# A change to a kernel

A Trainium2 kernel in Tile. Each change is traced through the code before it is run; then its result is given, and at the end why.

## The inputs

From the reference program:

~~~python
D_MODEL = 1024
BATCH = 1
SEQ = 2048
DEPTH = 1
CHUNK = 64
D_MIX = D_MODEL
EPS = 1e-6
NEG = -1e30
ATT_HEAD_DIM = 64
D_ATT = D_MIX // 4
ATT_HEADS = D_ATT // ATT_HEAD_DIM
ATT_LEFT_CHUNKS = 8
ATT_BAND = (ATT_LEFT_CHUNKS + 1) * CHUNK
MAX_REL = 128
N_REL = 2 * MAX_REL + 1
D_ML = D_MIX // 2
ML_HEADS = 4
ML_HEAD_DIM = D_ML // ML_HEADS
ML_CONV = 4
D_CONV = D_MIX - D_ATT - D_ML
CONV_WIDTH = 31
IN_SIZES = (D_ATT, D_ATT, D_ATT, D_ATT,
            D_ML, D_ML, D_ML, D_ML, D_ML,
            ML_HEADS, ML_HEADS,
            D_CONV, D_CONV, D_CONV)
D_IN = 4 * D_ATT + 5 * D_ML + 2 * ML_HEADS + 3 * D_CONV
kernel_name = "hybrid_chunk_attn_mlstm_conformer_conv"
_first_inputs = setup_inputs
_narrow_inputs = setup_inputs
~~~

The reference program's inputs, by name, type and shape:

~~~text
x: float32 [1, 2048, 1024]
norm_g: float32 [1, 1024]
w_in: float32 [1, 1024, 4360]
att_q_g: float32 [1, 64]
att_k_g: float32 [1, 64]
att_rel_bias: float32 [1, 4, 257]
ml_qk_conv_w: float32 [1, 4, 1024]
ml_qk_conv_b: float32 [1, 1024]
ml_b_i: float32 [1, 4]
ml_b_f: float32 [1, 4]
ml_out_g: float32 [1, 512]
cv_dw_w: float32 [1, 31, 256]
cv_dw_b: float32 [1, 256]
cv_ln_g: float32 [1, 256]
cv_ln_b: float32 [1, 256]
w_out: float32 [1, 1024, 1024]
~~~

## The kernel

This version passes the check below. Parts that the changes do not touch are left out, as marked.

~~~python
import collections
from contextlib import ExitStack
import concourse.bass as bass
import concourse.tile as tile
from concourse import mybir
from concourse.masks import make_identity
from concourse._compat import with_exitstack
F32 = mybir.dt.float32
F32R = mybir.dt.float32r
AF = mybir.ActivationFunctionType
ALU = mybir.AluOpType
AX = mybir.AxisListType
P = 128
S = 2048
D = 1024
TQ = 512
NQ = S // TQ
NB = TQ // P
KT = D // P
CS = 0.25 * 128.0 ** -0.5
# ... lines 21 to 31 stand in the diff
PLAN = ([("kv", TM, 8)] + [(f"c{a}{j}", CM, 2) for j in range(2) for a in "ba"]
# ... lines 33 to 42 stand in the diff
for _n, _k, _c in PLAN:
    PIECES[_n] = list(range(_at, _at + _c))
    _at += _c
NPIECE = _at
GATED = set(PIECES["qg"])
def order_of(q):
    return [f"out{i}" for i in range(8)] if q == NQ else (LATER if q else FIRST) + TAIL
LOG = None
@with_exitstack
def kernel_body(ctx: ExitStack, tc: tile.TileContext, x, xT, wp, wq, norm_g, qg, kg, bias, far,
                       mcw, mcb, gb, ml_g, cvw, cvb, ln_g, ln_b, out):
    nc = tc.nc
    PE, V, A, G = nc.tensor, nc.vector, nc.scalar, nc.gpsimd
    free = {"V": 0.0, "A": 0.0, "G": 0.0, "D": 0.0}
    wrote, read, grain = {}, {}, {}
    class Pool:
        def __init__(self, name, bufs, space=None):
            self.bufs, self.rings = bufs, {}
            self.pool = ctx.enter_context(tc.tile_pool(name=name, bufs=bufs, **({"space": space} if space else {})))
        def old(self, tag, bufs=None):
            ring = self.rings.get(tag, [])
            bufs = bufs or self.bufs
            return max([v for k, v in ends[ring[-bufs]].items()] + [0.0]) if len(ring) >= bufs else 0.0
        def tile(self, shape, dt, name, tag, bufs=None, cut=None, **k):
            t = self.pool.tile(shape, dt, name=name, tag=tag, **({"bufs": bufs} if bufs else {}), **k)
            n = t.tensor.name
            ends[n] = {"old": self.old(tag, bufs)}
            wrote[n, -1] = ends[n]["old"]
            if cut:
                grain[n] = cut
            self.rings.setdefault(tag, []).append(n)
            return t
    ends = collections.defaultdict(dict)
    const = Pool("const", 1)
    wpool = Pool("wpool", 2)
# ... lines 78 to 80 left out
    sl = Pool("sl", 2)
    sm = Pool("sm", 3)
    ps_mm = Pool("ps_mm", 2, bass.MemoryType.PSUM)
    ps_s = Pool("ps_s", 1, bass.MemoryType.PSUM)
    ps_t = Pool("ps_t", 2, bass.MemoryType.PSUM)
    ps_o = Pool("ps_o", 1, bass.MemoryType.PSUM)
    def ctile(shape, name, dt=F32):
# ... lines 88 to 102 stand in the diff
    mhalf = ctile([P, 16], "mhalf")
    G.memset(mhalf, -0.5)
    gx = ctile([P, KT], "gx")
# ... lines 106 to 120 left out
        dma(out=gqk, in_=qg.partition_broadcast(P))
        dma(out=kg_t, in_=kg.partition_broadcast(P))
        V.scalar_tensor_tensor(out=gqk, in0=gqk, scalar=0.125, in1=kg_t, op0=ALU.mult, op1=ALU.mult)
        dma(out=cvw_t, in_=cvw)
        V.tensor_scalar_mul(cvw_t, cvw_t, 0.5)
        dma(out=cvb_t, in_=cvb)
        dma(out=bias_t, in_=bias.rearrange("h p k -> p h k"))
        dma(out=far_t, in_=far.partition_broadcast(P))
        G.memset(bias_t[0:64, :, 192:256], NEG)
        dma(out=gb_t, in_=gb.partition_broadcast(P))
        dma(out=mcw_t, in_=mcw)
        dma(out=mcb_t, in_=mcb)
        dma(out=mlg, in_=ml_g)
        V.tensor_scalar_mul(mlg, mlg, 0.5)
        dma(out=lng, in_=ln_g)
        dma(out=lnb, in_=ln_b)
# ... lines 137 to 154 left out
    clk = {"t": 0.0, "tap": 0.0}
# ... lines 156 to 168 left out
    def busy(*aps):
        return max([max(read.get(k, 0.0), wrote.get(k, 0.0)) for ap in aps for k in keys(ap)]
                   + [wrote.get((ap.tensor.name, -1), 0.0) for ap in aps] + [0.0])
# ... lines 172 to 186 left out
    class Engine:
        def __init__(self, eng, key):
            self.eng, self.key = eng, key
        def __getattr__(self, name):
            fn = getattr(self.eng, name)
            def call(*a, **k):
                i = fn(*a, **k)
                aps = [v for v in a if isap(v)]
                out_ = [k["out"]] if "out" in k else aps[:1]
                aps = aps if "out" in k else aps[1:]
                acc = [k["accum_out"]] if isap(k.get("accum_out")) else []
# ... lines 198 to 217 left out
    V, A, G = Engine(V, "V"), Engine(A, "A"), Engine(G, "G")
    def dma(out, in_):
        start = max(clk["t"], rdy(in_), busy(out), free["D"])
        free["D"] = start + 4 * size(out) * out.shape[0] / 330e3
        was_read(in_, free["D"] + 1.0)
        was_written(out, free["D"] + 2.2)
        nc.sync.dma_start(out=out, in_=in_)
# ... lines 225 to 244 left out
    def spawn(gen, wait=0.0):
        c = {"g": gen, "r": clk["t"] + wait, "done": False}
        chains.append(c)
        return c
    def step(c):
        try:
            d = next(c["g"])
            c["r"] = clk["t"] + d if isinstance(d, (int, float)) else rdy(*d)
        except StopIteration:
            c["done"] = True
            chains.remove(c)
    def pace():
        while taps and free["V"] <= clk["t"] and clk["t"] - clk["tap"] >= TAP:
            clk["tap"] = clk["t"]
            fn, i = taps.pop(0)
            fn(i)
    def tick():
        for c in list(chains):
            if not c["done"] and c["r"] <= clk["t"]:
                step(c)
# ... lines 265 to 270 stand in the diff
                    if not c["done"]:
                        step(c)
                pace()
            else:
                t = min([c["r"] for c in chains] + ([until] if until is not None else []))
                if taps and free["V"] < t:
                    t = min(t, max(free["V"], clk["tap"] + TAP) + 0.01)
                stall(max(t, clk["t"] + 0.01), what)
                pace()
    def need(*aps, what=""):
        t = max([rdy(*aps)] + [wrote.get((ap.tensor.name, -1), 0.0) for ap in aps])
        if t > clk["t"]:
            wait_for(lambda: clk["t"] >= t, what or aps[0].tensor.name, t)
# ... lines 284 to 299 left out
    seq = [i for q, u in order for i in PIECES[u]]
    fresh = [i not in seq[:j] for j, i in enumerate(seq)]
    kept = {}
    ready = {}
    st = {"raw": 0, "next": 0, "used": 0, "at": 0, "lag": 0}
    raws = {}
    late = []
    box = {}
    def cols(i):
        return 528 if i in GATED else 512
    ring = []
    def ring_free():
        return len(ring) < WB or ring[-WB]()
    def new_w(i, j):
        flat = wpool.tile([P, 1056], F32R, name=f"w_{i}", tag="w", bufs=WB)
# ... lines 315 to 331 stand in the diff
    def feeder():
        while st["next"] < len(seq):
            j = st["next"]
            i = seq[j]
            raw_fetch()
            while late and rdy(late[0][1]) <= clk["t"]:
                keep(*late.pop(0))
            if not ring_free():
                yield 0.1
            elif not fresh[j]:
# ... lines 342 to 345 left out
                dma(out=f(w), in_=f(kept[i]))
                ready[j] = w
                st["next"] += 1
            elif j not in raws or rdy(raws[j]) > clk["t"] or free["A"] > clk["t"] + 1.0:
                yield 0.1
            else:
                w = new_w(i, j)
                raw = raws.pop(j)
# ... lines 354 to 359 stand in the diff
    def spent(n=1):
        for _ in range(n):
            ready.pop(st["used"])
            st["used"] += 1
    def next_unit(name):
        q, u = order[st["at"]]
        assert u == name, (u, name)
        st["at"] += 1
        return u
    def piece(j):
        wait_for(lambda: j in ready, "piece")
        need(ready[j])
# ... lines 372 to 378 stand in the diff
        ps = ps_mm.tile([P, 512], F32, name=f"pmm_{u}", tag="mm")
# ... lines 380 to 387 stand in the diff
        n = 264 if gated else 512
        step_ = 2 if gated else 1
        j0 = st["used"]
        ps = ps_new(u)
        c = slice(b * P, (b + 1) * P)
        i = 0
        for k in range(KT):
            w = piece((st["used"] if b == NB - 1 else j0 + k // step_))
            w = w[:, :, (k % step_) * n:(k % step_ + 1) * n] if gated else w
            need(xt[:, :, k, c])
            for s_, m_ in PASS:
                mm(ps[:, 0:n], xt[:, s_, k, c], w[:, m_, :], i == 0, i == 3 * KT - 1)
# ... lines 400 to 404 left out
    def cm(xt, u, ks=None):
        next_unit(u)
        ps = ps_new(u)
        i = 0
        for k in range(KT):
            w = piece(st["used"]).rearrange("p a (k c) -> p a k c", k=4)
            if ks is not None:
                wait_for(lambda: k in ks, f"{u} k{k}")
            need(xt[:, :, k, :])
            for s_, m_ in PASS:
                mm(ps, w[:, s_, k % 4, :], xt[:, m_, k, :], i == 0, i == 3 * KT - 1)
                i += 1
                tick()
            if k % 4 == 3:
                spent()
        return ps
    def split_to(mt, k, src):
        A.copy(out=mt[:, 0, k, :], in_=src)
        yield (mt[:, 0, k, :],)
        V.tensor_tensor(out=mt[:, 1, k, :], in0=src, in1=f(mt[:, 0, k, :]), op=ALU.subtract)
    done = set()
    def x_first(xt):
        rs = sm.tile([P, NB], F32, name="xrs", tag="xrs", bufs=2)
        ss = sm.tile([P, 2 * NB], F32, name="xss", tag="xss", bufs=1)
        xs = [io.tile([P, D], F32, name="xs", tag="io", padded_shape=[P, 1056]) for _ in range(2)]
        big = io.tile([P, 2, D], F32, name="xbig", tag="og", bufs=1, cut=D)
        xs += [big[:, i, :] for i in range(2)]
        for b in range(NB):
# ... lines 433 to 439 stand in the diff
            t = xs[b]
            yield (t,)
# ... lines 442 to 454 stand in the diff
            for hk in range(2):
                yield from bank_wait()
                pt, pt_ = bank("pxt")
# ... lines 458 to 473 stand in the diff
            yield max(0.0, busy(big) - clk["t"])
            for i in range(2):
                dma(out=big[:, i, :], in_=x[q * TQ + (b + i) * P:q * TQ + (b + i + 1) * P, :])
            for i in range(2):
                t = big[:, i, :]
                while rdy(t) > clk["t"] or ps_s.old("s") > clk["t"]:
                    yield max(0.05, max(rdy(t), ps_s.old("s")) - clk["t"])
                dump = ps_s.tile([P, D], F32, name="pdump", tag="s")
                A.activation(out=dump, in_=t, func=AF.Square, accum_out=ss[:, b + i:b + i + 1])
        yield (ss,)
# ... lines 484 to 490 stand in the diff
        yield from bank_wait()
# ... lines 492 to 506 stand in the diff
                t = xk[k - 2]
                yield (t, rb)
                yield max(0.0, busy(xt[:, 0, k - 2, :]) - clk["t"])
# ... lines 510 to 544 stand in the diff
    def do_kv(q, xt):
        next_unit("kv")
        cs = []
        for b in range(NB):
# ... lines 549 to 558 stand in the diff
        yield from norm_heads(raw, "q")
# ... lines 560 to 583 stand in the diff
        pend = []
        items = []
        qc = None
        att = [spawn(scores(q, items, pend)), spawn(attend(q, pend, ao))]
# ... lines 588 to 593 stand in the diff
        qb = q * NB + b
        n = min(qb + 1, 5)
        r0 = (qb + 1 - n) % 8
# ... lines 597 to 604 left out
        pss = ps_s.tile([P, 1024], F32, name="pss", tag="s")
        o_ = off
        for (c_, w_) in pieces:
# ... lines 608 to 614 stand in the diff
        if n == 5:
            V.memset(pss[64:128, off:off + 64], NEG)
        if lo:
            nf = sm.tile([P, 1], F32, name="nf", tag="nf")
            V.tensor_tensor_reduce(out=pr[:, 0:lo], in0=pss[:, off:off + lo],
# ... lines 620 to 622 left out
        V.tensor_tensor_reduce(out=pr[:, lo:nk], in0=pss[:, off + lo:off + nk],
                               in1=bias_t[:, h, 256 - nk + lo:256],
                               scale=-1.0, scalar=first, op0=ALU.add, op1=ALU.min, accum_out=nm)
        return pr, nm, n, qb
    def scores(q, items, pend):
        for i in range(4 * NB):
            while not items or len(pend) >= DEPTH:
# ... lines 630 to 639 stand in the diff
            spawn(soft(entry, pr[:, 0:n * P], nm, li))
    def soft(entry, pr, nm, li):
        yield (nm, pr)
        A.activation(out=pr, in_=pr, func=AF.Exp, scale=-1.0, bias=nm, accum_out=li)
        yield (li, pr)
        V.reciprocal(out=li, in_=li)
        V.tensor_scalar(out=pr, in0=pr, scalar1=li, scalar2=None, op0=ALU.mult)
        entry["ok"] = True
    def attend(q, pend, ao):
        pair = []
        for i in range(4 * NB):
            while not pend or not pend[0]["ok"]:
                yield 0.15
            e = pend[0]
            pr, n, qb, b_, h_ = e["pr"], e["n"], e["qb"], e["b"], e["h"]
# ... lines 655 to 661 stand in the diff
                yield from bank_wait()
                pt, pt_ = bank("ptp")
                for t in range(a0, a1):
                    tp(pt[:, t - a0, :], pr[:, t * P:(t + 1) * P])
                if eng is A:
                    A.copy(out=pT[:, a0:a1, :], in_=pt[:, 0:a1 - a0, :])
                else:
# ... lines 669 to 674 stand in the diff
                for t in range(n):
                    for hh in range(2):
# ... lines 677 to 682 stand in the diff
    def do_v(q, xt, vt):
        next_unit("v")
        for b in range(NB):
            ps = tm(xt, "v", b)
            A.copy(out=vt[:, :, b, 0:128], in_=ps.rearrange("p (h c) -> p h c", h=4))
            ps_done(ps)
    def gates(q, gt, FR, dd, cols, dec):
        fr = gt[:, 4:8, :].rearrange("p h b -> p (h b)")
        z = sm.tile([P, 16], F32, name="gz_", tag="gz_", bufs=1)
        z2 = sm.tile([P, 16], F32, name="gz2", tag="gz2", bufs=1)
        pp = sm.tile([P, 16], F32, name="gpp", tag="gpp", bufs=1)
        V.tensor_scalar(out=z, in0=fr, scalar1=-1.0, scalar2=None, op0=ALU.mult)
        V.tensor_tensor(out=z, in0=z, in1=fr, op=ALU.min)
        A.activation(out=z, in_=z, func=AF.Exp)
        yield (z,)
        V.tensor_scalar(out=z2, in0=z, scalar1=2.0, scalar2=None, op0=ALU.add)
        V.reciprocal(out=z2, in_=z2)
        V.tensor_tensor(out=z, in0=z, in1=z2, op=ALU.mult)
        V.tensor_tensor(out=z2, in0=z, in1=z, op=ALU.mult)
        V.tensor_scalar(out=pp, in0=z2, scalar1=1.0 / 17, scalar2=None, op0=ALU.mult)
        for j in (15, 13, 11, 9, 7, 5, 3):
            V.scalar_tensor_tensor(out=pp, in0=pp, scalar=1.0 / j, in1=z2, op0=ALU.add, op1=ALU.mult)
        V.scalar_tensor_tensor(out=pp, in0=pp, scalar=1.0, in1=z, op0=ALU.add, op1=ALU.mult)
        V.tensor_scalar(out=z, in0=fr, scalar1=0.0, scalar2=None, op0=ALU.min)
# ... lines 707 to 717 stand in the diff
        V.tensor_tensor_scan(out=rb, data0=rf, data1=zrow, initial=0.0, op0=ALU.add, op1=ALU.add)
        V.tensor_tensor(out=rc, in0=rc, in1=rb, op=ALU.subtract)
        V.tensor_tensor_scan(out=rcm, data0=rc, data1=rc, initial=NEG, op0=ALU.max, op1=ALU.max)
        yield (rcm, rb)
        yield from bank_wait()
        pt, pt_ = bank("ptr")
        tp(pt[0:1, 0, 0:NR], rcm[:, 127:128], NR)
        tp(pt[0:1, 0, NR:2 * NR], rb[:, 127:128], NR)
        row = sm.tile([1, 5, NR], F32, name="row", tag="row", bufs=1)
        V.tensor_copy(out=row[:, 0:2, :], in_=pt[0:1, 0, 0:2 * NR].rearrange("p (a b) -> p a b", a=2))
# ... lines 728 to 735 left out
        V.tensor_copy(out=m0.rearrange("p (h b) -> p h b", h=4), in_=mst[:, :, 0:NB])
        nx = row[:, 4, :]
        V.tensor_tensor(out=nx, in0=row[:, 0, :], in1=m0, op=ALU.max)
        V.tensor_scalar(out=nx, in0=nx, scalar1=-1.0, scalar2=None, op0=ALU.mult)
        dr = row[:, 2, :]
        V.tensor_tensor(out=dr, in0=m0, in1=nx, op=ALU.add)
        A.activation(out=dr, in_=dr, func=AF.Exp)
        yield (row,)
        dma(out=dd, in_=dr)
        dma(out=dec, in_=dd[0, :].partition_broadcast(P))
        yield from bank_wait()
        pt, pt_ = bank("ptc")
        tp(pt[0:NR, 0, 0:1], m0, 1)
        tp(pt[0:NR, 0, 1:2], nx, 1)
# ... lines 750 to 756 stand in the diff
        A.activation(out=rf, in_=rc, func=AF.Exp, bias=col[:, 1:2])
        yield (R2,)
        dma(out=FR, in_=R2)
        V.tensor_tensor(out=rb, in0=R2[:, 0, :], in1=rb, op=ALU.subtract)
        A.activation(out=rb, in_=rb, func=AF.Exp)
        yield (R,)
        yield from bank_wait()
        pt, pt_ = bank("ptw")
        for i, r in enumerate((rc, rf, rb)):
# ... lines 766 to 771 stand in the diff
    def do_o(q, xt):
        next_unit("o")
        og = io.tile([P, NB, 512], F32, name="og", tag="og", bufs=1, cut=P)
        for b in range(NB):
            ps = tm(xt, "o", b)
            A.activation(out=og[:, b, :], in_=ps, func=AF.Tanh, scale=0.5)
            ps_done(ps)
# ... lines 779 to 788 stand in the diff
        for j in range(3):
            V.scalar_tensor_tensor(out=acc, in0=raw[:, j:j + 512], scalar=mcw_t[:, i, j:j + 1], in1=acc,
                                   op0=ALU.mult, op1=ALU.add)
        G.tensor_copy(out=mch[:, i, :], in_=raw[:, 512:515])
        yield (acc,)
# ... lines 794 to 806 stand in the diff
        yield (dt, cols)
        for b in range(NB):
            V.scalar_tensor_tensor(out=dt[:, b, :], in0=dt[:, b, :], scalar=cols[:, 0, h, b:b + 1],
# ... lines 810 to 816 stand in the diff
        yield (k2,)
        yield from bank_wait()
        pk, pk_ = bank("pk")
        for b in range(NB):
            tp(pk[:, b, :], k2[:, b * P:(b + 1) * P])
        V.tensor_tensor(out=kw, in0=pk, in1=cols[:, 1, h, :].unsqueeze(2).to_broadcast([P, NB, P]),
                        op=ALU.mult)
        shut(pk_)
        while "q2" not in hb or "og" not in box:
            yield 0.5
        q2 = hb["q2"]
        og = box["og"]
        yield (q2, dt, iw)
        yield from bank_wait()
        pS, pS_ = bank("pS")
        for b in range(NB):
            c = slice(b * P, (b + 1) * P)
            mm(pS[:, b, :], k2[:, c], q2[:, c], True, True)
        V.scalar_tensor_tensor(out=dt, in0=pS, scalar=CS, in1=dt, op0=ALU.mult, op1=ALU.mult)
# ... lines 836 to 842 stand in the diff
            c = slice(b * P, (b + 1) * P)
            vv = vt[:, h, b, :]
            yield (dt, iw, kw, cst[h])
            while ps_o.old("o") > clk["t"] or rdy(dt, iw, kw, cst[h]) > clk["t"]:
                yield max(0.05, max(ps_o.old("o"), rdy(dt, iw, kw, cst[h])) - clk["t"])
            pp = ps_o.tile([P, 2, 256], F32, name="pp", tag="o")
            pu, ph = pp[:, 0, :], pp[:, 1, :]
            mm(pu[:, 0:129], kw[:, b, :], vv, True, True)
            mm(ph[:, 0:129], dt[:, b, :], vv, True, False)
            mm(ph[:, 0:129], iw[:, c], cst[h], False, True)
            V.scalar_tensor_tensor(out=cst[h], in0=cst[h], scalar=dec[:, h * NB + b:h * NB + b + 1],
                                   in1=pu[:, 0:129], op0=ALU.mult, op1=ALU.add)
            rd = sm.tile([P, 1], F32, name="rd", tag="rd")
            em = cols[:, 2, h, b:b + 1]
            V.tensor_scalar(out=rd, in0=ph[:, 128:129], scalar1=-1.0, scalar2=em, op0=ALU.mult, op1=ALU.max)
            V.scalar_tensor_tensor(out=rd, in0=ph[:, 128:129], scalar=em, in1=rd, op0=ALU.max, op1=ALU.max)
            V.reciprocal(out=rd, in_=rd)
            hm = og[:, b, hs]
# ... lines 861 to 867 stand in the diff
        yield (rs,)
        for b in range(NB):
            A.activation(out=og[:, b, hs], in_=og[:, b, hs], func=AF.Copy, scale=rs[:, b:b + 1])
        hb["want"] = True
        while ("z", h) not in box:
            yield 0.3
        yield (og[:, :, hs],)
        yield from bank_wait()
        pt, pt_ = bank("pto")
        for b in range(NB):
            tp(pt[:, b, :], og[:, b, hs])
        gz = box.pop(("z", h))
        V.scalar_tensor_tensor(out=gz, in0=pt.rearrange("p a b -> p (a b)"), scalar=mlg[:, h:h + 1], in1=gz,
                               op0=ALU.mult, op1=ALU.mult)
        shut(pt_)
# ... lines 883 to 904 stand in the diff
        ua = io.tile([P, 1056], F32, name="cvu", tag="io", cut=544)
        u = ua[:, 0:544]
        acc = ua[:, 544:1056]
# ... lines 908 to 913 stand in the diff
            A.activation(out=acc, in_=u[:, CW - 1:CW + 511], func=AF.Identity, scale=cvw_t[:, j, CW - 1:CW],
                         bias=cvb_t[:, j:j + 1])
            yield (acc,)
            taps.extend([(tap, i) for i in range(CW - 1)])
            box["taps", j] = True
        def tap(i):
            V.scalar_tensor_tensor(out=acc, in0=u[:, i:i + 512], scalar=cvw_t[:, j, i:i + 1], in1=acc,
                                   op0=ALU.mult, op1=ALU.add)
        spawn(first())
        return acc, u
    def ln_chain(convs, mt):
        while taps or not box.get(("taps", 1)) or not box.get(("taps", 0)):
            yield 0.5
        box.pop(("taps", 0))
# ... lines 928 to 931 left out
        for b in range(NB):
            yield from bank_wait()
# ... lines 934 to 942 left out
            rs = sm.tile([P, 1], F32, name="brs", tag="brs")
# ... lines 944 to 948 left out
        for j in range(2):
            while ("cz", j) not in box:
                yield 0.3
            yield (y[0], y[1])
            yield from bank_wait()
# ... lines 954 to 958 left out
            A.activation(out=t, in_=pt, func=AF.Tanh, scale=lng[:, j:j + 1], bias=lnb[:, j:j + 1])
            A.activation(out=u, in_=pt, func=AF.Identity, scale=lng[:, j:j + 1], bias=lnb[:, j:j + 1])
# ... lines 961 to 972 stand in the diff
        ps_done(ps)
        box[key] = t
    def att_gate(g, ps, ao):
# ... lines 976 to 1000 stand in the diff
    init_state()
    xks = None
    lnc = None
    for q in range(NQ):
        convs, heads, att, kdeps, gc = [], [], [], [], None
# ... lines 1006 to 1012 stand in the diff
                kdeps = do_kv(q, xt)
            elif u[:2] == "cb":
                if lnc:
                    wait_for(lambda: lnc["done"])
                convs.append(do_conv(q, xt, int(u[2]), xks))
            elif u == "qg":
                gt = sm.tile([P, 8, NB], F32, name="gt", tag="gt", bufs=1)
                ao = io.tile([P, 2, TQ], F32, name="ao", tag="ao", bufs=1)
                att = do_qg(q, xt, gt, ao, kdeps)
                cols_ = sm.tile([P, 3, 4, NB], F32, name="cols", tag="cols", bufs=2)
                dec = sm.tile([P, 4 * NB], F32, name="dec", tag="dec", bufs=2)
                FR = dram.tile([4 * NB, 2, P], F32, name="fr", tag="fr", bufs=2)
                dd = dram.tile([1, 4 * NB], F32, name="dd", tag="dd", bufs=2)
                gc = spawn(gates(q, gt, FR, dd, cols_, dec))
            elif u == "v":
                vt = io.tile([P, 4, NB, 129], F32, name="vt", tag="vt", bufs=1)
                G.memset(vt.rearrange("p h b c -> p (h b) c")[:, :, 128:129], 1.0)
                do_v(q, xt, vt)
            elif u == "o":
# ... lines 1032 to 1037 stand in the diff
                if h == 0:
                    box["mT"] = (xtile(f"mT_{q}"), q, set())
                heads.append(do_head(q, xt, h, vt, gc, cols_, dec, FR, heads[-1] if heads else None))
                if h == 3:
                    lnc = spawn(ln_chain(convs, box["mT"]))
            elif u[0] == "z":
                hb = heads[int(u[1])]
                wait_for(lambda: "want" in hb, u)
                step(spawn(gate(cm(xt, u), "gz", ("z", int(u[1])))))
            elif u[:2] == "cz":
                step(spawn(gate(cm(xt, u), "cz", (u[:2], int(u[2])))))
            elif u[:2] == "az":
# ... lines 1050 to 1062 stand in the diff
def _columns():
    import numpy as np
    o = np.cumsum([0, 256, 256, 256, 256, 512, 512, 512, 512, 512, 4, 4, 256, 256, 256])
    aq, ak, av, az, mq, mk, mv, mo, mz, mi, mf, ca, cb, cz = (int(v) for v in o[:14])
    r = np.arange
    c = {"kv": r(ak, ak + 512), "qg": np.concatenate([r(aq, aq + 256), r(mi, mi + 8)]), "v": r(mv, mv + 512),
         "o": r(mo, mo + 512)}
    for h in range(4):
        for n, b in (("mk", mk), ("mq", mq), ("z", mz)):
            c[f"{n}{h}"] = r(b + P * h, b + P * h + P)
    for j in range(2):
        for n, b in (("cb", cb), ("ca", ca), ("cz", cz), ("az", az)):
            c[f"{n}{j}"] = r(b + P * j, b + P * j + P)
    return c
def kernel(**inputs):
# ... lines 1078 to 1087 left out
    wp = np.zeros((NPIECE, P, 512), np.float32)
    for n, kind, _ in PLAN:
        w = w_out[:, :, P * int(n[3:]):P * int(n[3:]) + P] if n.startswith("out") else w_in[:, :, sel[n]]
        if n == "qg":
            wq = w.reshape(4, 2, P, 264).transpose(0, 2, 1, 3).reshape(4, P, 528)
# ... lines 1093 to 1118 left out
    for name, a in arrays.items():
        a = np.ascontiguousarray(a)
        feed[f"in_{name}"] = a
        args.append(nc.dram_tensor(f"in_{name}", a.shape, _mybir.dt.from_np(a.dtype),
                                   kind="ExternalInput").ap())
    args.append(nc.dram_tensor("out_0", (D, S), F32, kind="ExternalOutput").ap())
# ... lines 1125 to 1128 left out
~~~

## The check

Each version is built for the chip and then run in the instruction-level simulator with its race detector on. The run must end, and the outputs must be finite and agree with the reference within bounds. A version can fail by a data race, a semaphore race, a deadlock, NaN or inf, wrong values, a read of memory that it has not written, or a refusal by the build. The simulator fills memory that was never written with NaN and refuses most reads of bytes that still belong to an earlier tile. Tile gives a tile its slot at its first write; tiles of one tag take their slots in the order in which the code first writes them, while other ready work may be reordered; a deadlock over slots is found when the kernel is built.

## Change 1, to the kernel above

~~~diff
--- before.py
+++ after.py
@@ -21,11 +21,11 @@
 EPS = 1e-6
 NEG = -1e30
 CW = 31
-WB = 12
-LAG = 5
-XB, HB, AB, MB = 5, 4, 2, 1
-PTB, QSB, PRB = 2, 1, 3
+WB = 10
+LAG = 4
 DEPTH = 3
+SLOTS = {"X": (5, 512), "W": (4, 528), "H": (5, 512), "A": (2, 512), "M": (1, 516), "Q": (1, 768), "B": (2, 256), "R": (3, 640),
+         "T": (2, 640)}
 TAP = 1.2
 SEM = 0.12
 TM, CM = "tm", "cm"
@@ -33,10 +33,10 @@
         + [("qg", TM, 4), ("v", TM, 8), ("o", TM, 8)]
         + [(f"{n}{h}", CM, 2) for n in ("mk", "mq", "z") for h in range(4)]
         + [(f"{n}{j}", CM, 2) for n in ("az", "cz") for j in range(2)] + [(f"out{i}", CM, 2) for i in range(8)])
-FIRST = ["kv", "cb0", "ca0", "cb1", "ca1", "qg", "v", "o"]
-LATER = ["out0", "out1", "out2", "cb0", "ca0", "out3", "kv", "out4", "cb1", "ca1", "qg", "out5", "v", "out6", "o",
-         "out7"]
-TAIL = ["mk0", "mq0", "mk1", "mq1", "z0", "mk2", "mq2", "z1", "mk3", "mq3", "z2", "az0", "az1", "z3", "cz0", "cz1"]
+FIRST = ["kv", "cb0", "ca0", "cb1", "ca1", "qg", "v", "mk0", "mq0", "o", "mk1", "mq1"]
+LATER = ["out0", "out1", "out2", "cb0", "ca0", "out3", "kv", "out4", "cb1", "ca1", "qg", "out5", "v", "mk0", "mq0", "o",
+         "out6", "mk1", "mq1", "out7"]
+TAIL = ["z0", "mk2", "mq2", "z1", "mk3", "mq3", "z2", "az0", "az1", "z3", "cz0", "cz1"]
 KIND = {n: k for n, k, _ in PLAN}
 PIECES = {}
 _at = 0
@@ -88,15 +88,35 @@
         return const.tile(shape, dt, name=name, tag=name)
     def f(ap):
         return ap.bitcast(F32)
-    def slot(name, n, dt=F32, tag="H"):
-        return sl.tile([P, n], dt, name=name, tag=tag, bufs={"X": XB, "H": HB, "A": AB, "M": MB}[tag],
-                       padded_shape=[P, 516 if tag == "M" else 512])
+    in_use = {t: [] for t in SLOTS}
+    def can(tag):
+        u = in_use[tag]
+        return len(u) < SLOTS[tag][0] or u[-SLOTS[tag][0]] is None
+    def slot(name, n, dt=F32, tag="X"):
+        assert can(tag), (name, tag)
+        bufs, words = SLOTS[tag]
+        t = sl.tile([P, n], dt, name=name, tag=tag, bufs=bufs, padded_shape=[P, words])
+        in_use[tag].append(t.tensor.name)
+        return t
+    def drop(*aps):
+        for ap in aps:
+            for u in in_use.values():
+                if ap.tensor.name in u:
+                    u[u.index(ap.tensor.name)] = None
+    def take(name, n, dt=F32, tag="X"):
+        while not can(tag):
+            yield 0.1
+        return slot(name, n, dt, tag)
+    def grab(name, n, dt=F32, tag="X"):
+        wait_for(lambda: can(tag), f"slot {name}")
+        return slot(name, n, dt, tag)
     def xtile(name):
         return xpool.tile([P, 2, KT, TQ], F32R, name=name, tag="xT", cut=TQ)
     ident_0 = slot("ident_0", P)
     make_identity(nc, ident_0)
     ident_r = ctile([P, P], "ident_r", F32R)
     V.tensor_copy(out=ident_r, in_=ident_0)
+    drop(ident_0)
     ident = f(ident_r)
     ones = ctile([P, P], "ones")
     G.memset(ones, 1.0)
@@ -265,6 +285,7 @@
         pace()
     def wait_for(cond, what="", until=None):
         while not cond():
+            assert clk["t"] < 4000.0, what
             run = [c for c in chains if c["r"] <= clk["t"]]
             if run:
                 for c in run:
@@ -315,17 +336,15 @@
         ring.append(lambda: j < st["used"] and (not fresh[j] or i in kept))
         return flat[:, 0:2 * cols(i)].rearrange("p (a c) -> p a c", a=2)
     def raw_fetch():
-        while st["raw"] < min(len(seq), st["next"] + st["lag"]) and ring_free():
+        while st["raw"] < min(len(seq), st["next"] + st["lag"]):
             j = st["raw"]
             if fresh[j]:
-                flat = wpool.tile([P, 1056], F32, name=f"rw_{j}", tag="w", bufs=WB, cut=528)
-                ring.append(lambda: st["next"] > j + 1)
-                for a in range(2):
-                    i = seq[j + a]
-                    raw = flat[:, a * 528:a * 528 + cols(i)]
-                    dma(out=raw, in_=wq[i - PIECES["qg"][0]] if i in GATED else wp[i])
-                    raws[j + a] = raw
-            st["raw"] += 2
+                if not can("W"):
+                    return
+                i = seq[j]
+                raws[j] = slot(f"rw_{j}", cols(i), tag="W")
+                dma(out=raws[j], in_=wq[i - PIECES["qg"][0]] if i in GATED else wp[i])
+            st["raw"] += 1
     def keep(i, w):
         kept[i] = dram.tile([P, 2, cols(i)], F32R, name=f"wk_{i}", tag=f"wk_{i}")
         dma(out=f(kept[i]), in_=f(w))
@@ -354,6 +373,7 @@
                 (V.tensor_copy if j < 8 and j % 2 else A.copy)(out=w[:, 0], in_=raw)
                 (V if j < 8 and j % 2 == 0 else G).tensor_tensor(out=w[:, 1], in0=raw, in1=f(w[:, 0]),
                                                                  op=ALU.subtract)
+                drop(raw)
                 ready[j] = w
                 late.append((i, w))
                 st["next"] += 1
@@ -372,7 +392,7 @@
         return ready[j]
     held = []
     def ps_new(u):
-        wait_for(lambda: len(held) < 2, f"evac before {u}")
+        wait_for(lambda: len(held) < 2 or held[-2] is None, f"evac before {u}")
         t = ps_mm.old("mm")
         if t > clk["t"]:
             wait_for(lambda: clk["t"] >= t, f"evac before {u}", t)
@@ -380,8 +400,7 @@
         held.append(ps.tensor.name)
         return ps
     def ps_done(ps):
-        assert held[0] == ps.tensor.name
-        held.pop(0)
+        held[held.index(ps.tensor.name)] = None
     PASS = ((0, 0), (0, 1), (1, 0))
     def tm(xt, u, b):
         gated = u == "qg"
@@ -433,7 +452,7 @@
             dma(out=xs[b], in_=x[b * P:(b + 1) * P, :])
             if b == 0:
                 dma(out=gx, in_=norm_g)
-            st["lag"] = (4, 6, 8, 8)[b]
+            st["lag"] = (2, 3, 4, 4)[b]
             raw_fetch()
         st["lag"] = LAG
         for b in range(NB):
@@ -442,13 +461,15 @@
             dump = ps_s.tile([P, D], F32, name="pdump", tag="s")
             A.activation(out=dump[:, 0:512], in_=t[:, 0:512], func=AF.Square, scale=1.0 / 32,
                          accum_out=ss[:, 2 * b:2 * b + 1])
-            V.scalar_tensor_tensor(out=slot("xsq", 512), in0=t[:, 512:D], scalar=1.0 / D, in1=t[:, 512:D],
+            sq = yield from take("xsq", 512)
+            drop(sq)
+            V.scalar_tensor_tensor(out=sq, in0=t[:, 512:D], scalar=1.0 / D, in1=t[:, 512:D],
                                    op0=ALU.mult, op1=ALU.mult, accum_out=ss[:, 2 * b + 1:2 * b + 2])
             G.tensor_scalar(out=rs[:, b:b + 1], in0=ss[:, 2 * b:2 * b + 1], scalar1=ss[:, 2 * b + 1:2 * b + 2],
                             scalar2=EPS, op0=ALU.add, op1=ALU.add)
             G.tensor_tensor(out=rs[:, b:b + 1], in0=rs[:, b:b + 1], in1=mhalf[:, 0:1], op=ALU.pow)
             yield (rs,)
-            dg = slot("dg", 512, tag="X")[:, 0:P]
+            dg = yield from take("dg", P)
             A.activation(out=dg, in_=ident, func=AF.Copy, scale=rs[:, b:b + 1])
             yield (dg,)
             c = slice(b * P, (b + 1) * P)
@@ -458,16 +479,21 @@
                 for k in range(4):
                     mm(pt[:, k, :], t[:, (4 * hk + k) * P:(4 * hk + k + 1) * P], dg, True, True)
                 ks = slice(4 * hk, 4 * hk + 4)
-                xb = slot("xb", 512, tag="X").rearrange("p (a b) -> p a b", a=4)
+                xb = (yield from take("xb", 512)).rearrange("p (a b) -> p a b", a=4)
                 V.tensor_tensor(out=xb, in0=pt, in1=gx[:, ks].unsqueeze(2).to_broadcast([P, 4, P]), op=ALU.mult)
                 shut(pt_)
                 A.copy(out=xt[:, 0, ks, c], in_=xb)
                 V.tensor_tensor(out=xt[:, 1, ks, c], in0=xb, in1=f(xt[:, 0, ks, c]), op=ALU.subtract)
+                drop(xb)
+            drop(dg)
             done.add((0, b))
             if b == 1:
                 yield 0.1
                 load_consts()
-    def x_stat(q, rs):
+    def x_stat(q, rs, heads):
+        while not all(hb["c"]["done"] for hb in heads):
+            yield 0.3
+        box.pop("og", None)
         ss = sm.tile([P, NB], F32, name="xss4", tag="xss4", bufs=1)
         big = io.tile([P, 2, D], F32, name="xbig", tag="og", bufs=1, cut=D)
         for b in range(0, NB, 2):
@@ -484,7 +510,7 @@
         rsqrt(rs, ss, 1.0 / D, EPS, NB)
         done.add(("rs", q))
     def x_next(q, xt, rs, lnc, ks):
-        dg = slot("dg", 512, tag="A").rearrange("p (a b) -> p a b", a=4)
+        dg = (yield from take("dg", 512, tag="A")).rearrange("p (a b) -> p a b", a=4)
         for i in range(NB):
             A.activation(out=dg[:, i, :], in_=ident, func=AF.Copy, scale=rs[:, i:i + 1])
         yield (dg,)
@@ -492,15 +518,14 @@
         pr, pr_ = bank("prs")
         for b in range(NB):
             mm(pr[:, b, :], ones, dg[:, b, :], True, True)
-        rb = slot("rb", 512, tag="A")
+        rb = yield from take("rb", 512, tag="A")
         A.copy(out=rb, in_=pr.rearrange("p a b -> p (a b)"))
         shut(pr_)
+        drop(dg)
         xk = []
         for k in range(KT + 2):
             if k < KT:
-                while k > 2 and not lnc["done"]:
-                    yield 0.2
-                xk.append(slot("xk", 512, tag="X"))
+                xk.append((yield from take("xk", 512)))
                 yield max(0.0, busy(xk[-1]) - clk["t"])
                 dma(out=xk[-1], in_=xT[k * P:(k + 1) * P, q * TQ:(q + 1) * TQ])
             if k > 1:
@@ -510,35 +535,40 @@
                 V.scalar_tensor_tensor(out=t, in0=t, scalar=gx[:, k - 2:k - 1], in1=rb, op0=ALU.mult, op1=ALU.mult)
                 yield (t,)
                 yield from split_to(xt, k - 2, t)
+                drop(t)
                 ks.add(k - 2)
+        drop(rb)
     def norm_heads(raw, name):
-        sq = slot(name + "s", 256, tag="X")
+        sq = yield from take(name + "s", 256)
         A.activation(out=sq, in_=raw, func=AF.Square)
         yield (sq,)
         ss = sm.tile([P, 4], F32, name=name + "ss", tag="ass")
         V.tensor_reduce(out=ss, in_=sq.rearrange("p (h d) -> p h d", d=64), axis=AX.X, op=ALU.add)
+        drop(sq)
         rs = sm.tile([P, 4], F32, name=name + "rs", tag="ars")
         rsqrt(rs, ss, 1.0 / 64, EPS, 4)
         yield (rs,)
         n3 = raw.rearrange("p (h d) -> p h d", d=64)
         V.tensor_tensor(out=n3, in0=n3, in1=rs.unsqueeze(2).to_broadcast([P, 4, 64]), op=ALU.mult)
     def k_chain(q, b, ps):
-        raw = sl.tile([P, 256], F32, name="kr", tag="qkr")
+        raw = yield from take("kr", 256, tag="B")
         A.copy(out=raw, in_=ps[:, 0:256])
         A.copy(out=vR[:, (q * NB + b) % 8, :], in_=ps[:, 256:512])
         ps_done(ps)
         yield from norm_heads(raw, "k")
         n3 = raw.rearrange("p (h d) -> p h d", d=64)
         yield (raw,)
-        stk = slot("kstk", 512, F32R, "X").rearrange("p (a b) -> p a b", a=4)
+        stk = (yield from take("kstk", 512, F32R)).rearrange("p (a b) -> p a b", a=4)
         A.copy(out=stk[:, :, 0:64], in_=n3)
         yield (stk,)
         V.tensor_tensor(out=stk[:, :, 64:128], in0=n3, in1=f(stk[:, :, 0:64]), op=ALU.subtract)
+        drop(raw)
         yield (stk,)
         yield from bank_wait()
         pt, pt_ = bank("ptk", F32R)
         for h in range(4):
             tp(pt[:, h, :], stk[:, h, :])
+        drop(stk)
         pos = (q * NB + b) % 8
         A.copy(out=kT[:, :, pos * P:(pos + 1) * P], in_=pt)
         shut(pt_)
@@ -549,10 +579,11 @@
             if not q:
                 wait_for(lambda: (q, b) in done, f"x{b}")
             cs.append(spawn(k_chain(q, b, tm(xt, "kv", b))))
+            step(cs[-1])
             tick()
         return cs
     def q_chain(q, b, ps, gt, items, deps):
-        raw = sl.tile([P, 256], F32, name="qr", tag="qkr")
+        raw = yield from take("qr", 256, tag="B")
         A.copy(out=raw, in_=ps[:, 0:256])
         V.tensor_tensor(out=gt[:, :, b], in0=ps[:, 256:264], in1=gb_t, op=ALU.add)
         ps_done(ps)
@@ -560,24 +591,26 @@
         n3 = raw.rearrange("p (h d) -> p h d", d=64)
         V.tensor_tensor(out=n3, in0=n3, in1=gqk.unsqueeze(1).to_broadcast([P, 4, 64]), op=ALU.mult)
         yield (raw,)
-        stk = sl.tile([P, 4, 192], F32R, name="qstk", tag="qstk", bufs=QSB)
+        stk = (yield from take("qstk", 768, F32R, "Q")).rearrange("p (a b) -> p a b", a=4)
         A.copy(out=stk[:, :, 0:64], in_=n3)
         yield (stk,)
         V.tensor_tensor(out=stk[:, :, 64:128], in0=n3, in1=f(stk[:, :, 0:64]), op=ALU.subtract)
         V.tensor_copy(out=stk[:, :, 128:192], in_=f(stk[:, :, 0:64]))
+        drop(raw)
         yield (stk,)
         while not all(c["done"] for c in deps) or len(items) > 5:
             yield 0.3
         qT = []
         for v_ in range(2):
+            t = (yield from take(f"qT{v_}", 512, F32R)).rearrange("p (a b) -> p a b", a=4)
             yield from bank_wait()
-            t = slot(f"qT{v_}", 512, F32R, "X").rearrange("p (a b) -> p a b", a=4)
             pt, pt_ = bank("ptq", F32R)
             for h in range(4):
                 tp(pt[:, h, :], stk[:, h, 64 * v_:64 * v_ + P])
             A.copy(out=t, in_=pt)
             shut(pt_)
             qT.append(t)
+        drop(stk)
         items.extend([(b, h, qT) for h in range(4)])
     def do_qg(q, xt, gt, ao, kdeps):
         next_unit("qg")
@@ -588,6 +621,7 @@
         for b in range(NB):
             ps = tm(xt, "qg", b)
             qc = spawn(q_chain(q, b, ps, gt, items, list(kdeps) + ([qc] if qc else [])))
+            step(qc)
             tick()
         return att
     def att_s(q, b, h, qT):
@@ -608,7 +642,7 @@
             for v_ in range(2):
                 mm(pss[:, o_:o_ + w_], qT[v_][:, h, :], kT[:, h, c_:c_ + w_], v_ == 0, v_ == 1)
             o_ += w_
-        pr = sl.tile([P, 640], F32, name="pr", tag="pr", bufs=PRB)
+        pr = slot("pr", 640, tag="R")
         nm = sm.tile([P, 1], F32, name="nm", tag="nm")
         lo = max(0, nk - 256)
         first = -NEG
@@ -630,10 +664,12 @@
                 yield 0.2
             b, h, qT = items[0]
             yield (qT[0], qT[1])
-            while ps_s.old("s") > clk["t"]:
+            while ps_s.old("s") > clk["t"] or not can("R"):
                 yield max(0.05, ps_s.old("s") - clk["t"])
             items.pop(0)
             pr, nm, n, qb = att_s(q, b, h, qT)
+            if h == 3:
+                drop(*qT)
             li = sm.tile([P, 1], F32, name="li", tag="li", bufs=4)
             entry = {"pr": pr, "n": n, "qb": qb, "b": b, "h": h, "ok": False}
             pend.append(entry)
@@ -655,7 +691,7 @@
             if h_ == 0:
                 po_ = ps_o.tile([P, 2, P], F32, name="po", tag="po")
             yield (pr,)
-            pT = sl.tile([P, 5, P], F32, name="pT", tag="pT", bufs=PTB)
+            pT = (yield from take("pT", 640, tag="T")).rearrange("p (a b) -> p a b", a=5)
             for (a0, a1, eng) in ((0, min(n, 3), A), (3, n, V)):
                 if a1 <= a0:
                     continue
@@ -669,6 +705,7 @@
                     V.tensor_copy(out=pT[:, a0:a1, :], in_=pt[:, 0:a1 - a0, :])
                 shut(pt_)
             pend.pop(0)
+            drop(pr)
             pair.append(pT)
             if h_ % 2:
                 yield (pair[0], pair[1])
@@ -677,6 +714,7 @@
                         c = (h_ - 1 + hh) * 64
                         mm(po_[64 * hh:64 * hh + 64, h_ // 2, :], vR[:, (qb + 1 - n + t) % 8, c:c + 64],
                            pair[hh][:, t, :], t == 0, t == n - 1, share=0.5)
+                drop(*pair)
                 pair.clear()
             if h_ == 3:
                 A.copy(out=ao[:, :, b_ * P:(b_ + 1) * P], in_=po_)
@@ -707,11 +745,13 @@
         V.scalar_tensor_tensor(out=fr, in0=pp, scalar=-2.0, in1=z, op0=ALU.mult, op1=ALU.add)
         NR = 4 * NB
         yield (fr,)
+        R_ = yield from take("R", 512)
+        R2_ = yield from take("R2", 256)
         yield from bank_wait()
         pt, pt_ = bank("ptg")
         tp(pt[0:NR, 0, :], gt[:, 0:4, :].rearrange("p h b -> p (h b)"))
         tp(pt[0:NR, 1, :], fr)
-        R = sm.tile([NR, 4, P], F32, name="R", tag="R", bufs=1)
+        R = R_[0:NR, :].rearrange("p (a b) -> p a b", a=4)
         V.tensor_copy(out=R[:, 0:2, :], in_=pt[0:NR, 0:2, :])
         shut(pt_)
         rc, rf, rb, rcm = (R[:, i, :] for i in range(4))
@@ -750,7 +790,7 @@
         col = sm.tile([NR, 2], F32, name="col", tag="col", bufs=1)
         V.tensor_copy(out=col, in_=pt[0:NR, 0, 0:2])
         shut(pt_)
-        R2 = sm.tile([NR, 2, P], F32, name="R2", tag="R2", bufs=1)
+        R2 = R2_[0:NR, :].rearrange("p (a b) -> p a b", a=2)
         V.tensor_scalar(out=R2[:, 0, :], in0=rcm, scalar1=col[:, 0:1], scalar2=-1.0,
                         op0=ALU.max, op1=ALU.mult)
         A.activation(out=R2[:, 1, :], in_=R2[:, 0, :], func=AF.Exp, bias=col[:, 0:1])
@@ -766,6 +806,7 @@
             tp(pt[:, 0, i * NR:(i + 1) * NR], r, NR)
         V.tensor_copy(out=cols, in_=pt[:, 0, 0:3 * NR].rearrange("p (a h b) -> p a h b", a=3, h=4))
         shut(pt_)
+        drop(R_, R2_)
     def plus_one(t):
         yield (t,)
         V.tensor_scalar(out=t, in0=t, scalar1=1.0, scalar2=None, op0=ALU.add)
@@ -779,10 +820,10 @@
             spawn(plus_one(og[:, b, :]))
         return og
     def conv_silu(ps, i, hb, key):
-        raw = slot("mraw", 516, tag="M")
+        raw = yield from take("mraw", 516, tag="M")
         G.tensor_copy(out=raw[:, 0:3], in_=mch[:, i, :])
         A.copy(out=raw[:, 3:515], in_=ps)
-        acc = slot("macc", 512, tag="A")
+        acc = yield from take("macc", 512, tag="A")
         A.activation(out=acc, in_=ps, func=AF.Identity, scale=mcw_t[:, i, 3:4], bias=mcb_t[:, i:i + 1])
         ps_done(ps)
         yield (raw, acc)
@@ -794,13 +835,15 @@
         A.activation(out=raw[:, 0:512], in_=acc, func=AF.Tanh, scale=0.5)
         yield (raw,)
         V.scalar_tensor_tensor(out=acc, in0=raw[:, 0:512], scalar=1.0, in1=acc, op0=ALU.add, op1=ALU.mult)
+        drop(raw)
         hb[key] = acc
     def head_chain(q, h, hb, vt, gc, cols, dec, FR, before):
-        while not gc["done"] or before and "free" not in before:
-            yield 0.5
+        while not gc["done"] or before and "dt" not in before:
+            yield 0.3
         yield (FR,)
-        iw = slot("iw", TQ)
-        dt = slot("dt", TQ).rearrange("p (a b) -> p a b", a=4)
+        iw = yield from take("iw", TQ, tag="H")
+        dt = (yield from take("dt", TQ, tag="H")).rearrange("p (a b) -> p a b", a=4)
+        hb["dt"] = True
         yield max(0.0, busy(iw, dt) - clk["t"])
         for v_, t in ((0, dt), (1, iw.rearrange("p (a b) -> p a b", a=4))):
             dma(out=t, in_=FR[h * NB:(h + 1) * NB, v_, :].partition_broadcast(P))
@@ -810,7 +853,7 @@
                                    in1=mask, op0=ALU.add, op1=ALU.min)
         yield (dt,)
         A.activation(out=dt, in_=dt, func=AF.Exp)
-        kw = slot("kw", TQ).rearrange("p (a b) -> p a b", a=4)
+        kw = (yield from take("kw", TQ, tag="H")).rearrange("p (a b) -> p a b", a=4)
         while "k2" not in hb:
             yield 0.5
         k2 = hb["k2"]
@@ -836,7 +879,7 @@
         shut(pS_)
         V.scalar_tensor_tensor(out=iw, in0=q2, scalar=CS, in1=iw, op0=ALU.mult, op1=ALU.mult)
         ss = sm.tile([P, NB], F32, name="mss", tag="mss")
-        hb["taken"] = True
+        drop(k2, q2)
         mt = box["mT"]
         hs = slice(h * P, (h + 1) * P)
         for b in range(NB):
@@ -861,7 +904,7 @@
             V.scalar_tensor_tensor(out=hm, in0=ph[:, 0:128], scalar=rd, in1=hm, op0=ALU.mult, op1=ALU.mult)
             yield (hm,)
             A.activation(out=kw[:, b, :], in_=hm, func=AF.Square, accum_out=ss[:, b:b + 1])
-        hb["free"] = True
+        drop(iw, dt, kw)
         rs = sm.tile([P, NB], F32, name="mrs", tag="mrs")
         yield (ss,)
         rsqrt(rs, ss, 1.0 / P, 4.0 * EPS, NB)
@@ -883,22 +926,17 @@
         yield (gz,)
         k = h if h < 3 else 5
         yield from split_to(mt[0], k, gz)
+        drop(gz)
         mt[2].add(k)
     def do_head(q, xt, h, vt, gc, cols, dec, FR, before):
         hb = {}
         hb["c"] = spawn(head_chain(q, h, hb, vt, gc, cols, dec, FR, before))
-        ps = cm(xt, f"mk{h}")
-        if before:
-            wait_for(lambda: "taken" in before, "k slot")
-        a = spawn(conv_silu(ps, 4 + h, hb, "k2"))
-        step(a)
-        ps = cm(xt, f"mq{h}")
-        wait_for(lambda: a["done"], "q slot")
-        step(spawn(conv_silu(ps, h, hb, "q2")))
+        step(spawn(conv_silu(cm(xt, f"mk{h}"), 4 + h, hb, "k2")))
+        step(spawn(conv_silu(cm(xt, f"mq{h}"), h, hb, "q2")))
         return hb
     def do_conv(q, xt, j, ks=None):
         pb = cm(xt, f"cb{j}", ks)
-        t = slot("cvt", 512, tag="X")
+        t = grab("cvt", 512)
         A.activation(out=t, in_=pb, func=AF.Tanh, scale=0.5)
         ps_done(pb)
         pa = cm(xt, f"ca{j}")
@@ -908,6 +946,7 @@
         G.tensor_copy(out=u[:, 0:CW - 1], in_=cvh[:, j, :])
         V.scalar_tensor_tensor(out=u[:, CW - 1:CW + 511], in0=t, scalar=1.0, in1=pa, op0=ALU.add, op1=ALU.mult)
         ps_done(pa)
+        drop(t)
         def first():
             yield (u,)
             G.tensor_copy(out=cvh[:, j, :], in_=u[:, 512:512 + CW - 1])
@@ -961,12 +1000,14 @@
             shut(pt_)
             yield (t, u)
             V.scalar_tensor_tensor(out=t, in0=t, scalar=1.0, in1=u, op0=ALU.add, op1=ALU.mult)
-            V.scalar_tensor_tensor(out=t, in0=t, scalar=0.5, in1=box.pop(("cz", j)), op0=ALU.mult, op1=ALU.mult)
+            cz = box.pop(("cz", j))
+            V.scalar_tensor_tensor(out=t, in0=t, scalar=0.5, in1=cz, op0=ALU.mult, op1=ALU.mult)
+            drop(cz)
             yield (t,)
             yield from split_to(mt[0], 6 + j, t)
             mt[2].add(6 + j)
     def gate(ps, name, key):
-        t = slot(name, 512, tag="X")
+        t = yield from take(name, 512)
         A.activation(out=t, in_=ps, func=AF.Tanh, scale=0.5)
         yield (t,)
         V.scalar_tensor_tensor(out=t, in0=t, scalar=1.0, in1=ps, op0=ALU.add, op1=ALU.mult)
@@ -976,25 +1017,32 @@
         yield from gate(ps, "az", ("az", g))
         t = box.pop(("az", g))
         V.scalar_tensor_tensor(out=ao[:, g, :], in0=t, scalar=0.5, in1=ao[:, g, :], op0=ALU.mult, op1=ALU.mult)
+        drop(t)
         yield (ao,)
         mt = box["mT"]
         yield from split_to(mt[0], 3 + g, ao[:, g, :])
         mt[2].add(3 + g)
-    def finish(i, ps, xr, q):
+    def finish(i, ps, q):
+        while ("xr", q, i) not in box:
+            yield 0.1
+        xr = box.pop(("xr", q, i))
+        yield (xr,)
         V.tensor_tensor(out=xr, in0=ps, in1=xr, op=ALU.add)
         ps_done(ps)
         yield (xr,)
         dma(out=out[i * P:(i + 1) * P, q * TQ:(q + 1) * TQ], in_=xr)
+        drop(xr)
     def out_unit(i):
-        if i + 1 < KT:
-            fetch_x(i + 1)
+        fetch_x(i)
         ps = cm(box["mt"][0], f"out{i}", box["mt"][2])
-        step(spawn(finish(i, ps, box["xr"].pop(0), box["mt"][1])))
+        step(spawn(finish(i, ps, box["mt"][1])))
     def fetch_x(i):
-        q = box["mt"][1]
-        xr = slot("xr", 512)
+        spawn(fetching(i, box["mt"][1]))
+    def fetching(i, q):
+        xr = yield from take("xr", 512)
+        yield max(0.0, busy(xr) - clk["t"])
         dma(out=xr, in_=xT[i * P:(i + 1) * P, q * TQ:(q + 1) * TQ])
-        box.setdefault("xr", []).append(xr)
+        box["xr", q, i] = xr
     xt = xtile("xT_0")
     spawn(x_first(xt))
     spawn(feeder())
@@ -1006,7 +1054,7 @@
         for u in order_of(q):
             if u == "cb0" and q + 1 < NQ:
                 nrs = sm.tile([P, NB], F32, name="xrs", tag="xrs", bufs=2)
-                box["stat"] = spawn(x_stat(q + 1, nrs))
+                box["stat"] = spawn(x_stat(q + 1, nrs, box.get("heads", [])))
             if u.startswith("out"):
                 out_unit(int(u[3:]))
             elif u == "kv":
@@ -1032,6 +1080,7 @@
                 if "stat" in box:
                     st_ = box.pop("stat")
                     wait_for(lambda: st_["done"], "stat")
+                box.pop("og", None)
                 box["og"] = do_o(q, xt)
             elif u[:2] == "mk":
                 h = int(u[2])
@@ -1050,13 +1099,12 @@
                 if u == "az0":
                     wait_for(lambda: all(c["done"] for c in att), "attention")
                 step(spawn(att_gate(int(u[2]), cm(xt, u), ao)))
-        wait_for(lambda: all("free" in hb for hb in heads), "heads")
         box["mt"] = box["mT"]
+        box["heads"] = heads
         if q + 1 < NQ:
             xt = xtile(f"xT_{q + 1}")
             xks = set()
             spawn(x_next(q + 1, xt, nrs, lnc, xks))
-        fetch_x(0)
     for u in order_of(NQ):
         out_unit(int(u[3:]))
     wait_for(lambda: not chains, "end")
~~~

### Trace

1. The diff by hunk.
- Constants: `WB` 12 to 10, `LAG` 5 to 4, and `SLOTS` gives (bufs, words) for tags X, W, H, A, M, Q, B, R, T of pool `sl`.
- `FIRST`, `LATER`, `TAIL`: `mk0, mq0` move before `o`.
- `slot`, `can`, `drop`, `take`, `grab`: a trace-time record of slots; the default tag goes from H to X.
- `wait_for` gains an assert on `clk["t"] < 4000.0`.
- `raw_fetch`: raw weights go to tag W, one piece per tile.
- `ps_new`, `ps_done`: `held` is marked with None instead of popped (tag `mm`, 2 banks).
- `x_first`, `x_stat`, `x_next`, `norm_heads`, `k_chain`, `q_chain`, `att_s`, `scores`, `attend`: tiles come through `take`; `x_stat` waits on the previous heads; the `lnc` wait goes.
- `gates`: `R`, `R2` become views of X slots.
- `conv_silu`, `head_chain`, `do_head`: `taken` and `free` are replaced by `take` and `"dt"`.
- `gate`, `finish`, `fetching`, main loop: `xr` is fetched by a chain; `box.pop("og")`.

2. Space. The old `sl` tags come to 2560+2048+1024+516+512+768+1920+1280 = 10628 words and `w` to 12×1056 = 12672, total 23300. The new tags come to X 2560, W 2112, H 2560, A 1024, M 516, Q 768, B 512, R 1920, T 1280 = 13252, and `w` to 10560, total 23812. Growth is 512 words, 2048 bytes. `R` (2048 bytes) and `R2` (1024 bytes) leave `sm`, so the net change is −1024 bytes per partition.

3. What `can` guarantees. `u[-bufs] is None` demands that the tile `bufs` places back, in `tile()` order, has been dropped. Tile assigns slots at first write. A tile created early and written late holds no slot in between, so earlier reuse only finds more room. The danger is a `drop` traced before the last access. Several of them are checked below.
- `sq` in `x_first` is dropped before its single write, with no yield in between, and it is never read.
- `raw` in the feeder, `k_chain` and `q_chain` is dropped after its last `tensor_tensor` read.
- `drop(*qT)` follows `att_s` at h = 3, and items are popped in h order.
- `drop(pr)` follows the transposes; `drop(*pair)` follows the matmuls.
- `drop(k2, q2)` follows `pS` and `iw*q2`; `drop(iw, dt, kw)` follows the b loop.
- `drop(R_, R2_)` follows `V.tensor_copy(out=cols, ...)`.

All drops trail the last traced use, so slot waits point backwards in trace order.

4. PSUM `mm`. `held[-2] is None` lets a new tile start only once the tile two back is evacuated. With `finish` waiting on `xr`, tile n+1 may be marked before tile n. Then n+2 still waits for n, which matches a 2-bank ring.

5. Could `og` be read stale now that `mk0` precedes `o`? `head_chain` waits `while "q2" not in hb or "og" not in box`.
- For q = 0 the key is absent until `do_o` returns.
- For q = 1, 2, `x_stat` pops it after the previous heads are done. The `v` unit comes after `cb0`, but `x_stat` is a chain and may lag.
- For q = 3 the condition `q + 1 < NQ` is false, so no `x_stat` is spawned and nothing pops `og` until the `o` branch.

6. Quarter 3 by hand. The order is `..., qg, out5, v, mk0, mq0, o`. During `mk0` and `mq0`, `box["og"]` still names quarter 2's tile. `do_head` does `step(spawn(conv_silu(cm(xt,"mq0"), ...)))` and returns. That step runs to `yield (raw, acc)` or stops earlier in `take("mraw")`. `hb["q2"]` is set only after further yields. The main loop goes straight to `u == "o"`. `"stat"` is not in `box`, since the q = 2 one was popped at that quarter's `o`, so no chain steps before `box.pop("og", None)`. Head 0 therefore cannot see the old tile, and the pop closes it.

7. Quarters 1 and 2. At `o` the code waits on `st_["done"]` while chains step, so `q2` may be set then. If `x_stat` had not popped yet, the previous heads would still be running. But `out5` precedes `mk0`, and `cm(..., ks)` waits on `k in ks` for all k. `mt[2].add(k)` is each head's last act, so the heads are finished by `out0`. `x_stat`, spawned at `cb0`, pops on its first step. In quarter 3 the old `og` is likewise fully read before the new tile is written (bufs 1).

8. Trace-time deadlock on H (5 slots, three per head). Head h takes `iw` and `dt`, then sets `"dt"`; head h+1 may take its `iw` before head h takes `kw`. Worst order: iw0, dt0, iw1, dt1, kw0, which is five tiles. The next take, kw1 or iw2, needs iw0 dropped, and head 0 needs no further H slot, so it drops iw0, dt0, kw0. Then iw2 and dt2 may be taken as tiles 6 and 7, and kw1 as tile 8 needs tile 3, which is iw1, head 1's own tile. That would be a cycle. Head 2 is spawned only at `mk2`, after `z0` waits on `"want"` of head 0, set several yields after the drop. Head 1, polling at 0.1, takes kw1 as tile 6 first, provided its `dt` stage has passed. `mk1`, `mq1` and, after quarter 0, `out7` run in between, so this order is likely but depends on the modelled clock.

9. A and M. With A at 2 slots: k2(0), q2(0), then k2(1) needs k2(0) dropped, which needs `og`, and `o` precedes `mk1`. `conv_silu` of `mq0` takes M after `mk0`'s `drop(raw)`. `x_next` takes `dg` and `rb` after head 3's drop. `rb` is held until the `xk` loop ends, long before the next `mk0`.

10. X (5 slots) has long holders.
- Two `qT` per block, limited by `len(items) > 5`. Ring order can be qT(b)×2, `qs`, `R`, `R2`. The next take needs qT(b) dropped, and `scores` needs only tags R and T, so it progresses. `gates` holds `R` while taking `R2`, which waits only on older tiles.
- `cz0`, `cz1` are consumed by `ln_chain`, which shows no X take; the line that sets its `t` and `u` is left out.
- `xk` tiles: k and k+1 are held when k+2 is taken. That take needs the tile five back dropped. It would be `xk[k]` only if three foreign tiles came between, such as `xr` for out0, out1 and one more. `fetch_x(i)` runs once per unit, and `out0` blocks on `ks` with one `xr`. Later units are 24 matmuls apart, against short `xk` steps. The `xr` that is needed by `finish` waits only on older tiles.

11. Views. `R_[0:NR, :]` with NR = 16 starts at partition 0 and 512 = 4×128; `R2_` has 256 = 2×128. `qstk` 768 = 4×192 and `pT` 640 = 5×128 agree. W holds 528 words for gated pieces. `st["lag"]` of at most 4 equals the 4 W slots.

12. Weighing. No fault is certain. Space shrinks, drops follow last use, and Tile orders the accesses. The riskiest new access is head 0's read of `box["og"]` in quarter 3, closed by `box.pop("og", None)` before `do_o`. The remaining risk is a timing-dependent ring cycle on X or H, which would trip the clock assert at build, or a slot cycle from late first writes. The forecast is a pass.

Verdict before the run: it passes the check (chance of passing: 62 in 100).

### Result

The version read memory that it had not written, or went out of bounds.

~~~text
RuntimeError: Attempt to read data for sbuf tensor gt_737 (id: 131) accessed memory that's partially uninitialized
~~~

## Trying a fix

The message says that a read of `gt_737` met bytes never written. Its numbers are a tile name and an id. `q_chain` writes `gt[:, :, b]`, and change 1 put `yield from take("qr", 256, tag="B")` before that write. Tag B has 2 slots and Q has 1. A block can hold `qstk` while it waits on `deps`; the next two then hold both B slots, one waiting for Q. `step(qc)` for b = 3 then stops inside `take`. `do_qg` returns and `gates` is spawned; it reads `fr`, all four columns, with no wait for the chains. A repair must trace every column before `gates`. `step(qc)` already runs up to the first yield, so the write belongs above `take`. `kT` and `vR` are guarded by `deps`.

~~~diff
--- before.py
+++ after.py
@@ -584,7 +584,7 @@
         return cs
     def q_chain(q, b, ps, gt, items, deps):
+        V.tensor_tensor(out=gt[:, :, b], in0=ps[:, 256:264], in1=gb_t, op=ALU.add)
         raw = yield from take("qr", 256, tag="B")
         A.copy(out=raw, in_=ps[:, 0:256])
-        V.tensor_tensor(out=gt[:, :, b], in0=ps[:, 256:264], in1=gb_t, op=ALU.add)
         ps_done(ps)
         yield from norm_heads(raw, "q")
~~~

All four `gt` columns are now written inside `step(qc)`, before `do_qg` returns, so `gates` can only read written bytes. `ps` stays held until `A.copy`, as before, and no space is added. The modelled clock shifts slightly, which could reorder chains competing for X or H slots and expose a ring cycle. A fault later in the simulation could also have been hidden. Both risks look smaller than the direct cure, so a pass is expected. Chance of passing: 77 in 100.

The patched version passed the check.

The run confirms that writing `gt` above `take` ends the uninitialized read; the patched version was not run on a chip. The patch cures the fault and keeps the slot scheme. Which tiles held tag B when the chain stopped in `take` is inferred from the code; the message names only `gt`. "A repair must trace every column before `gates`" is too strict: before the first read of `gt` is enough, so `gates` could instead wait on a count of written columns.

## Why change 1 failed

The deciding rule comes from the builder and the code: dependencies follow traced order, so a read traced before a write is not made to wait for it. In the original kernel `sl.tile` for `qr` never yielded, and the `tick()` after `spawn` traced each `gt` write before `do_qg` returned. A chip would likely be harmed too (not run): the write and the read are both on VectorE, whose queue the Trainium skill's "PSUM — Partial Sum Buffer" page calls strict FIFO, so the gates would be computed from stale bytes.

The trace in hindsight. Step 3 narrowed the search: "The danger is a `drop` traced before the last access." It treated `take` as an allocation only, though its `while not can(tag): yield 0.1` postpones every write below it. No step visited `gt`, and none followed tag B's ring. Step 1 is loose in listing `x_stat`, `att_s` and `scores` among the functions whose tiles come through `take`: `att_s` calls `slot` directly after `scores` has tested `can("R")`, and `x_stat` takes no slot of `sl`. Step 10 touched `gates` only for `R` and `R2`, and step 4 considered only `finish` as a late evacuator.

Step 12's "Tile orders the accesses" holds only in traced order, which was the wrong order here. Step 10's "`scores` needs only tags R and T" is loose: T is taken by `attend`. The sums of step 2 recount correctly (23300, 23812, net −1024 bytes). Step 3's "All drops trail the last traced use" contradicts its own first bullet, since `drop(sq)` stands before the write of `sq`; this is harmless because no `yield` lies between.

Step 12 called head 0's read of `box["og"]` the riskiest new access, while the read that failed was that of `gt`. The possible ring cycles on H and X stopped neither this version, which was built and failed at a read in the simulator, nor the patched version, which passed.

To carry over. When a change puts a new yield or blocking allocation into a trace-time chain, list the writes below it and check that each reader outside that chain either waits on an explicit flag or is traced after a write that no yield can postpone.
